# A change to a kernel

A Trainium2 kernel in Tile. Each change is traced through the code before it is run; then its result is given, and at the end why.

## The inputs

From the reference program:

~~~python
D_MODEL = 1024
BATCH = 1
SEQ = 1024
DEPTH = 1
DEC_BATCH = 1
DEC_SEQ = 32
PAST_LEN = 512
CHUNK = 64
Q_BLOCK = 128
PLE_DIM = 256
EPS = 1e-6
A_HEADS = D_MODEL // 128
A_DIM = 64
A_VDIM = 2 * A_DIM
R_HEADS = D_MODEL // 128
R_DK = 64
R_DV = 128
ROPE_BASE = 10000.0
D_FF = -(-8 * D_MODEL // (3 * 256)) * 256
IN_WIDTHS = (
    A_HEADS * 2 * A_DIM,
    A_HEADS * 2 * A_DIM,
    A_HEADS * A_VDIM,
    R_HEADS * R_DK,
    R_HEADS * R_DK,
    R_HEADS * R_DV,
    R_HEADS * R_DV,
    D_MODEL,
    D_MODEL,
)
IN_WIDTH = sum(IN_WIDTHS)
kernel_name = "diffattn_retention_gated_stream_step"
_drawn_inputs = setup_inputs
def setup_inputs(seed: int = 0) -> dict:
    key = jax.random.key(seed)
    ks = jax.random.split(key, 24)
    f32 = jnp.float32
    def nrm(k, shape, s):
        return jax.random.normal(k, shape, f32) * s
    def gain(k, shape):
        return 1.0 + 0.02 * jax.random.normal(k, shape, f32)
    return {
        "x_prompt": nrm(ks[0], (BATCH, SEQ, D_MODEL), 1.0),
        "x_sample": nrm(ks[1], (DEC_BATCH, DEC_SEQ, D_MODEL), 1.0),
        "cache_attn_k": nrm(ks[2], (DEPTH, DEC_BATCH, PAST_LEN, A_HEADS, 2 * A_DIM), 1.0),
        "cache_attn_v": nrm(ks[3], (DEPTH, DEC_BATCH, PAST_LEN, A_HEADS, A_VDIM), 1.0),
        "state_ret": nrm(ks[4], (DEPTH, DEC_BATCH, R_HEADS, R_DK, R_DV), 0.5),
        "p_prompt": nrm(ks[5], (DEPTH, BATCH, SEQ, PLE_DIM), 1.0),
        "p_sample": nrm(ks[6], (DEPTH, DEC_BATCH, DEC_SEQ, PLE_DIM), 1.0),
        "w_in": nrm(ks[7], (DEPTH, D_MODEL, IN_WIDTH), D_MODEL ** -0.5),
        "g_mix_norm": gain(ks[8], (DEPTH, D_MODEL)),
        "g_q_norm": gain(ks[9], (DEPTH, A_DIM)),
        "g_k_norm": gain(ks[10], (DEPTH, A_DIM)),
        "lam_q": nrm(ks[11], (DEPTH, 2, A_DIM), 0.1),
        "lam_k": nrm(ks[12], (DEPTH, 2, A_DIM), 0.1),
        "g_sub_norm": gain(ks[13], (DEPTH, A_VDIM)),
        "g_ret_norm": gain(ks[14], (DEPTH, R_HEADS, R_DV)),
        "w_o": nrm(ks[15], (DEPTH, D_MODEL, D_MODEL), D_MODEL ** -0.5),
        "g_ffn_norm": gain(ks[16], (DEPTH, D_MODEL)),
        "w_ff_gate": nrm(ks[17], (DEPTH, D_MODEL, D_FF), D_MODEL ** -0.5),
        "w_ff_up": nrm(ks[18], (DEPTH, D_MODEL, D_FF), D_MODEL ** -0.5),
        "w_ff_down": nrm(ks[19], (DEPTH, D_FF, D_MODEL), D_FF ** -0.5),
        "g_ple_norm": gain(ks[20], (DEPTH, D_MODEL)),
        "w_ple": nrm(ks[21], (DEPTH, PLE_DIM, D_MODEL), PLE_DIM ** -0.5),
        "w_ple_gate": nrm(ks[22], (DEPTH, D_MODEL, D_MODEL), D_MODEL ** -0.5),
    }
def setup_inputs(seed=0):
    import zlib
    import numpy as np
    out = dict(_drawn_inputs(seed))
    spreads = {}
    factors = {'g_q_norm': 6.523,
     'lam_k': 8.0,
     'g_sub_norm': 6.88,
     'g_ret_norm': 8.0,
     'g_ffn_norm': 4.478,
     'g_ple_norm': 8.0}
    for name, (base, spread) in spreads.items():
        noise = np.random.default_rng([zlib.crc32(name.encode()), seed]).standard_normal(out[name].shape)
        drawn = base * np.exp(spread * noise) if base else spread * noise
        out[name] = __import__('jax').numpy.asarray(drawn.astype(out[name].dtype))
    for name, factor in factors.items():
        out[name] = (out[name] * factor).astype(out[name].dtype)
    return out
~~~

## The kernel

This version passes the check below. Parts that the changes do not touch are left out, as marked.

~~~python
import math
from contextlib import ExitStack
import numpy as np
import concourse.bass as bass
import concourse.bass_isa as bass_isa
import concourse.tile as tile
from concourse import mybir
from concourse._compat import with_exitstack
F32 = mybir.dt.float32
F16 = mybir.dt.float16
BF16 = mybir.dt.bfloat16
I32 = mybir.dt.int32
AF = mybir.ActivationFunctionType
ALU = mybir.AluOpType
AX = mybir.AxisListType
PSUM = bass.MemoryType.PSUM
ABSMAX = bass_isa.ReduceOp.absmax
P = 128
D = 1024
KD = D // P
T = 1056
TP = 1024
TS = 32
NT = 9
H = 8
FF = 2816
NF = FF // P
PAST = 512
CH = 352
NCH = 3
EPS = 1e-6
LAM_INIT = 0.8 - 0.6 * math.exp(-0.3 * 0)
NEG = -3.0e38
LAG = 4
MARGIN = 0.3
def _f(x):
    return float(x)
LAT = 0.13
def V(n, f=1.0, x=0.0):
    return {"V": 0.07 + x + f * n / 960.0}
def S(n, x=0.0):
    return {"S": 0.1 + x + n / 1200.0}
def G(n, x=0.0):
    return {"G": 0.15 + x + 0.0021 * n}
def M(us):
    return {"M": us}
def DM(mb):
    return {"D": mb * 2.9}
def either(*ds):
    out = {}
    for d in ds:
        out.update(d)
    return out
class Flow:
    def __init__(self, buffers):
        self.free = {e: 0.0 for e in "MVSGD"}
        self.buffers = {k: [0.0] * n for k, n in buffers.items()}
        self.waiting = {k: [] for k in buffers}
        self.events, self.sleepers = {}, {}
        self.ready, self.n, self.now = [], 0, 0.0
    def add(self, gen, prio=0, at=None):
        self.n += 1
        self._step([gen, prio, self.n, self.now if at is None else at, None, False], None)
    def _step(self, c, value):
        while True:
# ... lines 66 to 71 left out
            if isinstance(spec, dict):
                if c[5] and "M" not in spec:
                    c[3] += LAT
                elif "M" in spec and not c[5]:
                    c[3] += MARGIN
                c[4], c[5] = spec, "M" in spec
# ... lines 78 to 80 left out
            if kind == "get":
                pool = self.buffers[key]
                if not pool:
                    self.waiting[key].append(c)
                    return
# ... lines 86 to 97 left out
            elif kind == "later":
                self.add(iter_later(*key), c[1], c[3])
            elif kind == "set":
                self.events[key] = c[3]
                t = c[3]
# ... lines 103 to 110 left out
            elif kind == "wait":
                if key not in self.events:
                    self.sleepers.setdefault(key, []).append(c)
                    return
                c[3] = max(c[3], self.events[key])
    def run(self):
        while self.ready:
# ... lines 118 to 128 left out
            self._step(c, e)
        assert not self.sleepers and not any(self.waiting.values())
def iter_later(key, us):
    yield ("delay", us)
    yield ("put", key)
def drain(gen):
    spec = next(gen, None)
    while spec is not None:
        try:
            spec = gen.send(next(iter(spec)) if isinstance(spec, dict) else None)
        except StopIteration:
            return
@with_exitstack
def kernel_body(
# ... lines 143 to 156 left out
    st0: bass.AP,
    rot: bass.AP,
    cst: bass.AP,
    rows: bass.AP,
# ... lines 161 to 167 left out
):
    nc = tc.nc
    DT = tc.tile_pool
# ... lines 171 to 173 left out
    pw_d = dram.tile([KD, P, T], F32, name="pw_d")
    x1_d = dram.tile([KD, P, T], F32, name="x1_d")
    mix_d = dram.tile([H, P, 2, T], F16, name="mix_d")
    def sm(n, tag, bufs=2, dt=F32):
        return small.tile([P, n], dt, tag=tag, name=tag, bufs=bufs)
    def p2of(out, src, n, tag):
        c = sm(n, tag + "c")
        yield V(n)
        nc.vector.tensor_scalar(out=c, in0=src, scalar1=1e-6 if tag == "gn" else 1e-18,
                                scalar2=1e18, op0=ALU.max, op1=ALU.min)
        yield V(n)
        nc.vector.tensor_scalar(out=out.bitcast(I32), in0=c.bitcast(I32), scalar1=0x7F800000,
                                scalar2=None, op0=ALU.bitwise_and)
    cst_sb = const.tile([P, 3, P], F32, name="cst_sb")
# ... lines 188 to 190 left out
    neghalf = const.tile([P, 4], F32, name="neghalf")
    nc.vector.memset(neghalf, -0.5)
    gcol_sb = const.tile([P, 3, KD], F32, name="gcol_sb")
    gS = const.tile([P, 3, KD], F32, name="gS")
    gd = const.tile([P, 3], F32, name="gd")
    mixun = const.tile([P, H], F32, name="mixun")
# ... lines 197 to 199 left out
    def stage():
        return stg.tile([P, 2 * T], F32, tag="st", name="st")
    def wtile():
        return wpool.tile([P, 3 * NF * P], F16, tag="w", name="w")
    def spread_max(amax, n, tag):
# ... lines 205 to 207 left out
        pt = ps_o.tile([P, 512], F32, tag="o", name="mt")
# ... lines 209 to 243 left out
    def weight_scale_now(amax, n, gi, tag):
        g = weight_scale(amax, n, gi, tag)
        try:
            while True:
                next(g)
        except StopIteration as e:
            return e.value
    pending = []
    def step():
        if pending:
            pending.pop(0)()
    def norm_steps(acc, dg, tag, split, late=0):
        pending.extend([lambda: None] * late)
        B = CH // 4
        box = []
        def first():
            ps = pss.tile([P, 512], F32, tag="ss", name="ss")
# ... lines 261 to 272 left out
        def second():
            ps, d = box
            nc.tensor.matmul(out=ps[:, 0:CH], lhsT=ones32[0:B], rhs=d[0:B], start=True, stop=True)
            split(ps[:, 0:CH])
        pending.extend((first, second))
    def split_x(g, xhi, xlo, xf, k, rs, gi):
        nc.vector.scalar_tensor_tensor(out=g, in0=xf, scalar=gS[:, gi, k:k + 1], in1=rs, op0=ALU.mult, op1=ALU.mult)
        nc.scalar.copy(xhi, g)
        eng = nc.gpsimd if k % 2 else nc.vector
        eng.tensor_tensor(out=xlo, in0=g, in1=xhi, op=ALU.subtract)
    def square_sum(pool, xf, k0, k1, acc):
        for k in range(k0, k1):
            sq = acc if k == 0 else pool.tile([P, CH], F32, tag="sq", name="sq")
            nc.scalar.activation(sq, xf(k), AF.Square)
            if k:
                nc.vector.tensor_tensor(out=acc, in0=acc, in1=sq, op=ALU.add)
    ENG = {"V": nc.vector, "S": nc.scalar, "G": nc.gpsimd}
    def copy(e, out, in_):
        (nc.scalar.copy if e == "S" else ENG[e].tensor_copy)(out, in_)
    def load_block_steps(src, w, b, gi, tag, rowf, out, tail=False):
# ... lines 293 to 298 left out
        for q in range(4):
            sq = st[:, 2 * q:2 * q + 2]
            if rowf is not None:
                yield V(512)
                nc.vector.tensor_tensor(out=sq, in0=sq, in1=rowf[:, 2 * q:2 * q + 2].unsqueeze(2).broadcast_to([P, 2, 256]),
# ... lines 304 to 320 left out
    def mm3(ps, wh, wl, ah, al, first, last):
        nc.tensor.matmul(out=ps, lhsT=wh, rhs=ah, start=first, stop=False)
        nc.tensor.matmul(out=ps, lhsT=wh, rhs=al, start=False, stop=False)
        nc.tensor.matmul(out=ps, lhsT=wl, rhs=ah, start=False, stop=last)
    def pair_tile():
        return wtile()[:, 0:KD * 1024].rearrange("p (k a c) -> p k a c", k=KD, a=2), [None, None]
    def load_pair(srcs, gi, tag, rowf=None):
        w, d = pair_tile()
        for b in range(2):
            drain(load_block_steps(srcs[b], w, b, gi, tag, rowf, d, True))
        return w, d
    with ExitStack() as pa:
        xh = xh_pool.tile([P, KD, 2, T], F16, tag="xh", name="xh")
        ca = pa.enter_context(DT(name="ca", bufs=1))
        xs = ca.tile([P, KD, 2 * TS], F16, name="xs")
        id16 = ca.tile([P, P], F16, name="id16")
        mrow = ca.tile([1, P], BF16, name="mrow")
        nc.vector.memset(mrow, 0.0)
        nc.vector.memset(mrow[:, 0:64], 1.0)
        mneg = ca.tile([1, 64], BF16, name="mneg")
        nc.vector.memset(mneg, NEG)
        dec_sb = ca.tile([P, H, 2], F32, name="dec_sb")
        gqk = ca.tile([P, 2, P], F32, name="gqk")
        qkp2 = ca.tile([P, 2], F32, name="qkp2")
        scs = ca.tile([P, 1], F32, name="scs")
        kun = ca.tile([P, 1], F32, name="kun")
        kbound = ca.tile([P, 1], F32, name="kbound")
        lam = ca.tile([P, 1], F32, name="lam")
        nlam = ca.tile([P, 1], F32, name="nlam")
        lsc = ca.tile([P, 1], F32, name="lsc")
        lun = ca.tile([P, 1], F32, name="lun")
        gsub = ca.tile([P, P], F32, name="gsub")
        mb_a = ca.tile([P, 1], F32, name="mb_a")
# ... lines 354 to 359 left out
        cs_sb = hp.tile([P, NT, 2, 32], F32, name="cs_sb")
        kT = hp.tile([P, 3, T], F16, name="kT")
        vh = hp.tile([P, NT, 2, P], F16, name="vh")
        oa = hp.tile([P, NT, P], F32, name="oa")
        qk = hp.tile([P, NT, P], F32, name="qk")
# ... lines 365 to 367 left out
        gsc = ca.tile([P, 3], F32, name="gsc")
        def const_a():
# ... lines 370 to 383 left out
            nc.vector.tensor_scalar(out=gd, in0=gp2, scalar1=_f(2.0 ** -23), scalar2=None, op0=ALU.mult)
            yield ("set", "gsc")
        def const_c():
            yield DM(0.2)
            nc.sync.dma_start(out=cst_sb, in_=cst)
            yield ("delay", 2.0)
            yield ("set", "id")
            yield DM(0.5)
            nc.sync.dma_start(out=gb, in_=gbc)
            yield ("delay", 2.0)
            yield ("set", "gb")
            yield V(P)
            nc.vector.tensor_copy(id16, id32)
        def const_b():
            yield ("get", "th")
            yield ("get", "z")
            rows_sb = wk.tile([P, 3, P], F32, tag="th", name="th").rearrange("p a c -> p (a c)")
            lam_sb = wk.tile([P, 2, P], F32, tag="z", name="z", bufs=3)
# ... lines 402 to 461 left out
            yield ("put", "z")
            yield ("set", "const")
        def norm_x(i):
            R = P if i < NT - 1 else TS
# ... lines 466 to 469 left out
            if i == 2:
                yield DM(0.3)
                nc.sync.dma_start(out=cs_sb, in_=rot)
            yield ("get", "xc")
            xf = xw[:, i % 3 * D:(i % 3 + 1) * D]
# ... lines 475 to 479 left out
            sq = pp_.tile([P, 1024], F32, tag="p", name="xsq")
# ... lines 481 to 504 left out
            for b in range(2):
                yield ("get", "o")
                yield M(0.45)
                pt = ps_o.tile([P, 512], F32, tag="o", name="t").rearrange("p (b c) -> p b c", b=4)[:, :, 0:R]
# ... lines 509 to 521 left out
                yield ("put", "o")
            yield ("set", ("x", i))
        def project(w, ps, i):
            t0 = i * P
# ... lines 526 to 536 left out
        def fold(i, ps):
            if i < NT - 1:
                return ps, "pj"
            yield ("get", "p")
            yield S(512)
            su = pp_.tile([P, 1024], F32, tag="p", name="su")[0:TS, 0:512]
            nc.scalar.copy(su, ps[64:96])
            for j in (1, 0):
                yield V(512)
                nc.vector.tensor_tensor(out=su, in0=ps[TS * j:TS * j + TS], in1=su, op=ALU.add)
            yield ("put", "pj")
            return su, "p"
        def rms_small(ss, R, n, tag):
            yield G(0, 0.5 + 0.2 * n)
            r = sm(n, tag + "r", 6)
            nc.gpsimd.tensor_scalar(out=ss[0:R], in0=ss[0:R], scalar1=EPS, scalar2=None, op0=ALU.add)
            nc.gpsimd.tensor_tensor(out=r[0:R], in0=ss[0:R], in1=neghalf[0:R, 0:n], op=ALU.pow)
            return r
        def prep_head_a(h, w, e):
            yield ("wait", "const")
            for b in range(2):
                yield ("wait", ("w", 0, h, b))
            if h > 1:
                yield ("wait", ("b", h - 2, NT - 1))
            dA = w[1]
            s0 = hp.tile([64, P], F32, tag="s0", name="s0", bufs=2)
            nc.sync.dma_start(out=s0, in_=st0[h])
            gr = hp.tile([P, P], F32, tag="grn", name="grn", bufs=2)
            nc.sync.dma_start(out=gr, in_=grn[h])
            yield V(1, 1.0, 0.08)
            do_p = sm(1, "dop")
            nc.vector.tensor_scalar(out=do_p, in0=dA[1], scalar1=lun, scalar2=_f(2.0 ** 20), op0=ALU.mult, op1=ALU.mult)
            ddec = sm(2, "ddec")
            nc.vector.tensor_scalar(out=ddec, in0=dec_sb[:, h], scalar1=dA[1], scalar2=None, op0=ALU.mult)
            e.update(s0=s0, gr=gr, do_p=do_p, ddec=ddec, S=None)
            yield ("set", ("pa", h))
        def cache_steps(h, dA, e):
            yield ("get", "st")
# ... lines 575 to 617 left out
            kcs = hp.tile([P, 3, PAST], F16, tag="kcs", name="kcs")
            vcs = hp.tile([P, 4, 2, P], F16, tag="vcs", name="vcs")
# ... lines 620 to 632 left out
            yield ("put", "st")
            yield ("set", ("cache", h))
        def attend(key, i, R, q4, sblocks, masked, vblocks, NK, sc_ap, do_ap):
            pm, Z = [], sm(2, "Z", 6)
            nm = sm(2, "nm", 6)
            for m in range(2):
                yield ("get", "sc")
                yield M((2 * NK / 2400.0 + 0.21 * len(sblocks) + 0.1 * masked))
                ps = ps_s.tile([P, 1024], F32, tag="sc", name="sc")
# ... lines 642 to 647 left out
                if m:
                    yield ("put", "q4")
                    yield ("set", ("s",) + key)
                yield V(NK)
                nc.vector.tensor_reduce(out=nm[0:R, m:m + 1], in_=ps[0:R, 0:NK], axis=AX.X, op=ALU.max, negate=True)
# ... lines 653 to 657 left out
                pt = pp_.tile([P, 1024], F32, tag="p", name="p")
# ... lines 659 to 678 left out
            aT = wk.tile([P, 2, 8, P], F16, tag="aT", name="aT")
            for j0 in range(0, nb_, 4):
# ... lines 681 to 683 left out
                pt = ps_o.tile([P, 512], F32, tag="o", name="t").rearrange("p (b c) -> p b c", b=4)
# ... lines 685 to 689 left out
                n, nj = vblocks[js[-1]][0], len(js)
                hi = aT[0:n, 0, j0:j0 + nj, 0:R]
                g = yield either(S(nj * R, 0.05), V(nj * R, 1.0, 0.06))
                if g == "S":
                    nc.scalar.activation(hi, pt[0:n, 0:nj, 0:R], AF.Copy, scale=lsc[0:n])
                else:
                    nc.vector.tensor_scalar(out=hi, in0=pt[0:n, 0:nj, 0:R], scalar1=lsc[0:n], scalar2=None, op0=ALU.mult)
                yield V(nj * R, 1.0, 0.06)
                nc.vector.scalar_tensor_tensor(out=aT[0:n, 1, j0:j0 + nj, 0:R], in0=pt[0:n, 0:nj, 0:R], scalar=lsc[0:n], in1=hi,
                                               op0=ALU.mult, op1=ALU.subtract)
                yield ("put", "o")
            yield ("get", "o")
            yield M(0.165 * nb_)
            po = ps_o.tile([P, 512], F32, tag="o", name="po")[0:R, 0:P]
            for j in range(nb_):
                n, v_hi, v_lo = vblocks[j]
                nc.tensor.matmul(out=po, lhsT=aT[0:n, 0, j, 0:R], rhs=v_hi, start=(j == 0), stop=False)
                nc.tensor.matmul(out=po, lhsT=aT[0:n, 0, j, 0:R], rhs=v_lo, start=False, stop=False)
            for j in range(nb_):
                n, v_hi, v_lo = vblocks[j]
                nc.tensor.matmul(out=po, lhsT=aT[0:n, 1, j, 0:R], rhs=v_hi, start=False, stop=(j == nb_ - 1))
            yield ("put", "aT")
            yield ("set", ("av",) + key)
            yield ("get", "of")
            yield S(P, 0.05)
            of = wk.tile([P, P], F32, tag="of", name="of")
            nc.scalar.activation(of[0:R], po, AF.Copy, scale=dz[0:R])
            yield ("put", "o")
            yield S(P, 0.0)
            sq = wk.tile([P, P], F32, tag="sqj", name="sqj", bufs=1)
            ss = sm(1, "oss", 6)
            nc.scalar.activation(sq[0:R], of[0:R], AF.Square, scale=_f(P ** -0.5), accum_out=ss[0:R])
            r = yield from rms_small(ss, R, 1, "oa")
            if key[0]:
                yield ("wait", ("mx", key[0] - 1, i))
            yield V(P, 1.0, 0.06)
            nc.vector.scalar_tensor_tensor(out=oa[0:R, i], in0=of[0:R], scalar=r[0:R], in1=gsub[0:R],
                                           op0=ALU.mult, op1=ALU.mult)
            yield ("put", "of")
        def rotary(h, i, R, zr):
            zrv = zr.rearrange("p (a b c) -> p a b c", a=2, b=2)
            qkv = qk[:, i].rearrange("p (a b c) -> p a b c", a=2, b=2)
            yield G(128)
            ta = wk.tile([P, 2, 2, 32], F32, tag="ta", name="ta")
            cosb = cs_sb[0:R, i, 0].unsqueeze(1).unsqueeze(1).broadcast_to([R, 2, 2, 32])
            nc.gpsimd.tensor_tensor(out=ta[0:R], in0=zrv[0:R], in1=cosb, op=ALU.mult)
            yield G(128)
            tb = wk.tile([P, 2, 2, 32], F32, tag="tb", name="tb")
            sinb = cs_sb[0:R, i, 1].unsqueeze(1).unsqueeze(1).broadcast_to([R, 2, 2, 32])
            nc.gpsimd.tensor_tensor(out=tb[0:R], in0=zrv[0:R], in1=sinb, op=ALU.mult)
            if h:
                yield ("wait", ("ret", h - 1, i))
            yield G(64)
            nc.gpsimd.tensor_tensor(out=qkv[0:R, :, 0], in0=ta[0:R, :, 0], in1=tb[0:R, :, 1], op=ALU.subtract)
            yield G(64)
            nc.gpsimd.tensor_tensor(out=qkv[0:R, :, 1], in0=ta[0:R, :, 1], in1=tb[0:R, :, 0], op=ALU.add)
        def values(h, i, R, ps, kv, zr, dA, e, buf, key):
            yield ("prio", -1)
            t0 = i * P
            yield S(P, 0.05)
            nc.scalar.activation(kv[0:R, 1], ps[0:R, 256:384], AF.Copy, scale=dA[1][0:R])
            if h and i < NT - 1:
                yield ("wait", ("av", h - 1, NT - 2))
            vs_ = _f(2.0 ** -20) if i < NT - 1 else e["vsc"][0:R]
            yield S(P)
            nc.scalar.activation(vh[0:R, i, 0], ps[0:R, 256:384], AF.Copy, scale=vs_)
            for b in range(2):
                yield S(64, 0.05)
                nc.scalar.activation(zr[0:R, 64 * b:64 * b + 64], ps[0:R, 384 + 64 * b:448 + 64 * b], AF.Copy,
                                     scale=e["ddec"][0:R, b:b + 1])
            yield V(P)
            nc.vector.scalar_tensor_tensor(out=vh[0:R, i, 1], in0=ps[0:R, 256:384], scalar=vs_, in1=vh[0:R, i, 0],
                                           op0=ALU.mult, op1=ALU.subtract)
            yield ("put", buf)
            yield ("prio", 1)
            yield ("set", ("v",) + key)
            yield from rotary(h, i, R, zr)
            yield ("put", "rot")
        def unit_a(h, i, ps, dA, e):
            R = P if i < NT - 1 else TS
            t0 = i * P
            yield ("wait", ("pa", h))
            if i == NT - 1:
                yield ("wait", ("cache", h))
            yield ("prio", -1)
            ps, buf = yield from fold(i, ps)
            yield ("get", "z")
            yield S(256, 0.05)
            z = wk.tile([P, 2, P], F32, tag="z", name="z", bufs=3)
            nc.scalar.activation(z[0:R], ps[0:R, 0:256], AF.Copy, scale=dA[0][0:R])
            yield ("get", "kv")
            kv = wk.tile([P, 2, P], F32, tag="kv", name="kv", bufs=3)
            yield ("get", "rot")
            zr = wk.tile([P, P], F32, tag="zr", name="zr")
            flow.add(values(h, i, R, ps, kv, zr, dA, e, buf, (h, i)), 1)
            yield ("prio", 0)
            zg = z.rearrange("p a (b c) -> p (a b) c", b=2)
            yield ("get", "sqz")
            yield S(256)
            sq = wk.tile([P, 4, 64], F32, tag="sqz", name="sqz")
            nc.scalar.activation(sq[0:R], zg[0:R], AF.Square, scale=0.125)
            yield V(256)
            ss = sm(4, "qss", 6)
            nc.vector.tensor_reduce(out=ss[0:R], in_=sq[0:R], axis=AX.X, op=ALU.add)
            yield ("put", "sqz")
            r = yield from rms_small(ss, R, 4, "qk")
            g = yield either(G(256), V(256))
            ENG[g].tensor_tensor(out=zg[0:R], in0=zg[0:R], in1=r[0:R].unsqueeze(2).broadcast_to([R, 4, 64]), op=ALU.mult)
            g = yield either(G(256), V(256))
            ENG[g].tensor_tensor(out=z[0:R], in0=z[0:R], in1=gqk[0:R], op=ALU.mult)
            yield ("wait", ("v", h, i))
            yield G(128)
            nc.gpsimd.tensor_tensor(out=kv[0:R, 0], in0=z[0:R, 1], in1=kun[0:R].broadcast_to([R, P]), op=ALU.mult)
            nc.sync.dma_start(out=kvo[h, t0:t0 + R], in_=kv[0:R])
            yield ("later", ("kv", 3.0))
            if i == NT - 1:
                yield V(P, 0.5)
                nc.vector.tensor_scalar(out=z[0:R, 1], in0=z[0:R, 1], scalar1=e["kre"][0:R], scalar2=None, op0=ALU.mult)
            yield ("get", "qst")
            yield S(384, 0.1)
            st = wk.tile([P, 5, 2, 64], F16, tag="qst", name="qst")
            zqk = z[0:R].rearrange("p a (m c) -> p a m c", m=2)
            sf = st[0:R].rearrange("p g a c -> p (g a) c")
            nc.scalar.copy(sf[:, 0:4:3], zqk[:, 0])
            nc.scalar.copy(st[0:R, 2:4], zqk[:, 1].unsqueeze(2).broadcast_to([R, 2, 2, 64]))
            yield V(256, 1.0, 0.07)
            nc.vector.tensor_tensor(out=sf[:, 1:3], in0=zqk[:, 0], in1=sf[:, 0:4:3], op=ALU.subtract)
            nc.vector.tensor_tensor(out=st[0:R, 4], in0=zqk[:, 1], in1=st[0:R, 2:4, 0], op=ALU.subtract)
            yield ("put", "z")
            yield ("get", "o")
            yield M(0.28)
            pt = ps_o.tile([P, 1024], F16, tag="o", name="t")
            ptv = pt[:, 0:640].rearrange("p (g c) -> p g c", g=5)
            for g in range(5):
                nc.tensor.transpose(out=ptv[:, g, 0:R], in_=st[0:R, g].rearrange("p a c -> p (a c)"), identity=id16[0:R, 0:R])
            yield ("put", "qst")
            if h and i < NT - 1:
                yield ("wait", ("s", h - 1, NT - 2))
            g = yield either(V(384, 0.5), S(384, -0.09))
            copy(g, kT[:, :, t0:t0 + R], ptv[:, 2:5, 0:R])
            yield ("get", "q4")
            g = yield either(V(256, 0.5), S(256, -0.07))
            q4 = wk.tile([P, 2, P], F16, tag="q4", name="q4")
            copy(g, q4[:, :, 0:R], ptv[:, 0:2, 0:R])
            yield ("put", "o")
            if i < NT - 1:
                if i:
                    yield ("wait", ("k", h, i - 1))
                yield ("set", ("k", h, i))
                NK = t0 + P
                sblocks = [(b0, min(512, NK - b0), kT[:, :, b0:min(b0 + 512, NK)]) for b0 in range(0, NK, 512)]
                yield from attend((h, i), i, R, q4, sblocks, True, [(P, vh[:, j, 0], vh[:, j, 1]) for j in range(i + 1)],
                                  NK, scs, e["do_p"])
            else:
                sblocks = [(0, PAST, e["kcs"]), (PAST, TS, kT[:, :, t0:t0 + TS])]
                vblocks = [(P, e["vcs"][:, j, 0], e["vcs"][:, j, 1]) for j in range(4)]
                vblocks.append((TS, vh[0:TS, i, 0], vh[0:TS, i, 1]))
                yield from attend((h, i), i, R, q4, sblocks, False, vblocks, PAST + TS, e["sc"], e["do_s"])
            yield ("put", "A")
            yield ("set", ("oa", h, i))
        def prep_head_b(h, w, e):
            yield ("wait", ("pa", h))
            for b in range(2):
                yield ("wait", ("w", 1, h, b))
            if h > 1:
                yield ("wait", ("b", h - 2, NT - 1))
            mbr = sm(1, "mbr")
            dB = w[1]
            yield V(128)
            nc.vector.tensor_reduce(out=mbr, in_=e["gr"], axis=AX.X, op=ALU.max, apply_absolute_value=True)
            yield V(1)
            nc.vector.tensor_scalar(out=mbr, in0=mbr, scalar1=dB[0], scalar2=_f(2.0 ** 35), op0=ALU.mult, op1=ALU.mult)
            bd = sm(1, "bd")
            yield V(1)
            nc.vector.tensor_scalar(out=bd, in0=mbr, scalar1=mb_a, scalar2=11.4, op0=ALU.add, op1=ALU.mult)
            bp2 = sm(1, "bp2")
            yield from p2of(bp2, bd, 1, "bd")
            yield V(1)
            nc.vector.tensor_scalar(out=mixun[:, h:h + 1], in0=bp2, scalar1=_f(2.0 ** -14), scalar2=None, op0=ALU.mult)
            smx = sm(1, "smx")
            yield V(1)
            nc.vector.reciprocal(smx, bp2)
            yield V(1)
            nc.vector.tensor_scalar(out=smx, in0=smx, scalar1=8192.0, scalar2=None, op0=ALU.mult)
            hdB = sm(2, "hdB")
            for b in range(2):
                yield V(1)
                nc.vector.tensor_scalar(out=hdB[:, b:b + 1], in0=dB[b], scalar1=0.5, scalar2=None, op0=ALU.mult)
            yield V(P, 0.5)
            nc.vector.tensor_scalar(out=e["gr"], in0=e["gr"], scalar1=hdB[:, 0:1], scalar2=None, op0=ALU.mult)
            e.update(smx=smx, hdB=hdB)
            yield ("set", ("pb", h))
            if h + 1 == H:
                yield ("set", "mixun")
        def retention(h, i, R, vr, e, box):
            yield ("get", "o")
            yield M(0.11)
            pr = ps_o.tile([P, 512], F32, tag="o", name="pr")
            nc.tensor.transpose(out=pr[:, 0:R], in_=qk[0:R, i], identity=id32[0:R, 0:R])
            qT = wk.tile([P, 2, P], F32, tag="qT", name="qT")
            g = yield either(V(128), S(128, -0.06))
            copy(g, qT[64:128, 1, 0:R], pr[0:64, 0:R])
            g = yield either(V(128), S(128, -0.06))
            copy(g, qT[:, 0, 0:R], pr[:, 0:R])
            if 0 < i < NT - 1:
                yield ("wait", ("S", h, i - 1))
            S_in = e["s0"] if i == NT - 1 else e["S"]
            yield ("get", "o")
            yield M(0.7)
            por = ps_o.tile([P, 512], F32, tag="o", name="por")[0:R, 0:P]
            nc.tensor.matmul(out=pr[0:R, 256:256 + R], lhsT=qT[64:128, 0, 0:R], rhs=qT[64:128, 1, 0:R], start=True, stop=True)
            if S_in is not None:
                nc.tensor.matmul(out=por, lhsT=qT[0:64, 0, 0:R], rhs=S_in, start=True, stop=False)
            nc.tensor.matmul(out=pr[0:64, 384:512], lhsT=qk[0:R, i, 64:128], rhs=vr[0:R], start=True, stop=True)
            yield V(128)
            inn = wk.tile([P, P], F32, tag="inn", name="inn")
            nc.vector.tensor_tensor(out=inn[0:R, 0:R], in0=pr[0:R, 256:256 + R], in1=cmask[0:R, 0:R], op=ALU.mult)
            yield M(0.22)
            nc.tensor.matmul(out=por, lhsT=inn[0:R, 0:R], rhs=vr[0:R], start=(S_in is None), stop=True)
            box.append(por)
            yield ("set", ("ret", h, i))
            gT = _f((1.0 - 2.0 ** (-5 - h)) ** R)
            yield V(128)
            Sn = hp.tile([64, P], F32, tag="S", name="S", bufs=3)
            if S_in is None:
                nc.vector.tensor_scalar(out=Sn, in0=pr[0:64, 384:512], scalar1=gT, scalar2=None, op0=ALU.mult)
            else:
                nc.vector.tensor_tensor(out=Sn, in0=S_in, in1=pr[0:64, 384:512], op=ALU.add)
                yield V(128, 0.5)
                nc.vector.tensor_scalar(out=Sn, in0=Sn, scalar1=gT, scalar2=None, op0=ALU.mult)
            yield ("put", "o")
            e["S"] = Sn
            yield ("set", ("S", h, i))
            if i >= NT - 2:
                nc.sync.dma_start(out=ro[i - (NT - 2), h], in_=Sn)
        def unit_b(h, i, ps, dB, e):
            R = P if i < NT - 1 else TS
            t0 = i * P
            yield ("wait", ("pb", h))
            hdB, smx = e["hdB"], e["smx"]
            if i == 0:
                yield ("get", "mix")
                e["mixT"] = hp.tile([P, 2, T], F16, tag="mixT", name="mixT")
            yield ("prio", -1)
            ps, buf = yield from fold(i, ps)
            yield ("get", "ret")
            yield S(P, 0.05)
            vr = wk.tile([P, P], F32, tag="vr", name="vr")
            nc.scalar.activation(vr[0:R], ps[0:R, 0:128], AF.Copy, scale=dB[0][0:R])
            yield ("get", "th")
            yield S(P, 0.05)
            th = wk.tile([P, 3, P], F32, tag="th", name="th")
            nc.scalar.activation(th[0:R, 0], ps[0:R, 128:256], AF.Tanh, scale=hdB[0:R, 0:1])
            yield S(256, 0.05)
            nc.scalar.activation(th[0:R, 1:3], ps[0:R, 256:512].rearrange("p (a c) -> p a c", a=2), AF.Tanh,
                                 scale=hdB[0:R, 1:2])
            yield V(P)
            gu = wk.tile([P, P], F32, tag="gu", name="gu")
            nc.vector.scalar_tensor_tensor(out=gu[0:R], in0=th[0:R, 0], scalar=1.0, in1=ps[0:R, 128:256],
                                           op0=ALU.add, op1=ALU.mult)
            yield ("put", buf)
            yield ("prio", 0)
            box = []
            yield from retention(h, i, R, vr, e, box)
            yield ("put", "ret")
            por = box[0]
            yield S(P, 0.0)
            sq = wk.tile([P, P], F32, tag="sqj", name="sqj", bufs=1)
            ss = sm(1, "rss", 6)
            nc.scalar.activation(sq[0:R], por, AF.Square, scale=_f(P ** -0.5), accum_out=ss[0:R])
            r = yield from rms_small(ss, R, 1, "or")
            yield V(P, 1.0, 0.06)
            of = wk.tile([P, P], F32, tag="orf", name="orf", bufs=3)
            nc.vector.scalar_tensor_tensor(out=of[0:R], in0=por, scalar=r[0:R], in1=e["gr"][0:R], op0=ALU.mult, op1=ALU.mult)
# ... lines 964 to 970 left out
            mx = wk.tile([P, P], F32, tag="mx", name="mx", bufs=3)
            nc.vector.scalar_tensor_tensor(out=mx[0:R], in0=th[0:R, 1], scalar=1.0, in1=oa[0:R, i], op0=ALU.add, op1=ALU.mult)
            yield ("set", ("mx", h, i))
            yield ("put", "th")
            g = yield either(G(P), V(P))
# ... lines 976 to 978 left out
            pt = ps_o.tile([P, 512], F32, tag="o", name="t")[:, 0:R]
# ... lines 980 to 987 left out
            yield ("put", "B")
            yield ("set", ("b", h, i))
            if i == NT - 1:
                nc.sync.dma_start(out=mix_d[h] if h + 1 < H else tail["mixs"][:, h], in_=e["mixT"])
                yield ("delay", 4.0)
                yield ("put", "mix")
        def load_w(h, ab, res, prio, split=False):
            def steps(b0, b1):
                if b0 == 0:
                    yield ("get", "w")
                    res.extend(pair_tile())
                    yield ("set", ("wt", ab, h))
                yield ("wait", ("wt", ab, h))
                for b in range(b0, b1):
                    yield from load_block_steps(win[h, 2 * ab + b], res[0], b, 0, "wAB"[1 + ab], None, res[1])
                    yield ("set", ("w", ab, h, b))
            if split:
                flow.add(steps(0, 1), prio)
                flow.add(steps(1, 2), prio)
            else:
                flow.add(steps(0, 2), prio)
        tail = dict(wos=[None, None])
        def load_wo(b):
            yield ("get", "w")
            yield ("wait", "mixun")
            w, d = pair_tile()
            tail["wos"][b] = w, d
            for j in range(2):
                yield from load_block_steps(wo[2 * b + j], w, j, None, "o", mixun, d)
        def load_ple():
            yield ("get", "w")
            w = wtile()
            parts, ds = [], []
            for n, (src, c, o) in enumerate(((pT, T, 0), (wple, D, 4 * T))):
                t = w[:, o:o + 4 * c].rearrange("p (a k c) -> p a k c", a=2, k=2)
                yield ("get", "st")
                st = stage()[:, 0:2 * c].rearrange("p (k c) -> p k c", k=2)
                yield DM(1.0)
                nc.sync.dma_start(out=st, in_=src)
                yield ("delay", 2.0)
                am4 = sm(4, "wam4", 3)
                cuts = [(k, slice(c // 2 * j, c // 2 * (j + 1))) for k in range(2) for j in range(2)]
                for q, (k, cs) in enumerate(cuts):
                    yield V(c // 2)
                    nc.vector.tensor_reduce(out=am4[:, q:q + 1], in_=st[:, k, cs], axis=AX.X, op=ALU.max, apply_absolute_value=True)
                yield V(4)
                am = sm(1, "wam", 3)
                nc.vector.tensor_reduce(out=am, in_=am4, axis=AX.X, op=ALU.max)
                s, d = yield from weight_scale(am, 1, None, "ple%d" % n, False)
                for k, cs in cuts:
                    yield S(c // 2, 0.08)
                    nc.scalar.activation(t[:, 0, k, cs], st[:, k, cs], AF.Copy, scale=s)
                    yield V(c // 2, 1.0, 0.06)
                    nc.vector.scalar_tensor_tensor(out=t[:, 1, k, cs], in0=st[:, k, cs], scalar=s, in1=t[:, 0, k, cs],
                                                   op0=ALU.mult, op1=ALU.subtract)
                yield ("put", "st")
                parts.append(t)
                ds.append(d)
            yield V(1)
            d = sm(1, "pled")
            nc.vector.tensor_tensor(out=d, in0=ds[0], in1=ds[1], op=ALU.mult)
            tail["ple"] = parts + [d]
            yield ("set", "ple")
        def ple(part):
            yield ("wait", "ple")
            pp16, wp16, pd = tail["ple"]
            for m in range(2 * part, KD, 4):
                for pair in (((m, 0), (m, 1)), ((m + 1, 0), (m + 1, 1)), ((m, 2), (m + 1, 2))):
                    for n, (j, c) in enumerate(pair):
                        yield ("get", "pj")
                        yield M(0.89)
                        pp = ps_j.tile([P, 512], F32, tag="pj", name="pj")[:, 0:CH]
                        js, cs = slice(j * P, (j + 1) * P), slice(c * CH, (c + 1) * CH)
                        for k in range(2):
                            mm3(pp, wp16[:, 0, k, js], wp16[:, 1, k, js], pp16[:, 0, k, cs], pp16[:, 1, k, cs], k == 0, k == 1)
                        if n == 0:
                            yield ("get", "p")
                        g = yield either(S(CH), V(CH))
                        if n == 0:
                            pws = pp_.tile([P, 1024], F32, tag="p", name="pws")[:, 0:2 * CH].rearrange("p (a t) -> p a t", a=2)
                        if g == "S":
                            nc.scalar.activation(pws[:, n], pp, AF.Copy, scale=pd)
                        else:
                            nc.vector.tensor_scalar(out=pws[:, n], in0=pp, scalar1=pd, scalar2=None, op0=ALU.mult)
                        yield ("put", "pj")
                    yield DM(0.35)
                    if c < 2:
                        nc.sync.dma_start(out=pw_d[j, :, 0:2 * CH], in_=pws.rearrange("p a t -> p (a t)"))
                    else:
                        nc.sync.dma_start(out=pw_d[m:m + 2, :, 2 * CH:3 * CH].rearrange("m p t -> p m t"), in_=pws)
                    yield ("later", ("p", 2.2))
        def stream():
            env, wAs, wBs = {}, {0: []}, {}
            flow.add(const_a(), 0)
            flow.add(const_c(), 0)
            flow.add(const_b(), 0)
            load_w(0, 0, wAs[0], 0, True)
            flow.add(norm_x(0), 0)
            for i in range(1, NT):
                flow.add(norm_x(i), 0)
            for s in range(NT * H + LAG):
                h, i = divmod(s, NT)
                if h < H:
                    if i == 0:
                        if h == 0:
                            env[0] = {}
                            flow.add(prep_head_a(0, wAs[0], env[0]), 2)
                        yield ("wait", ("w", 0, h, 0))
                        yield ("wait", ("w", 0, h, 1))
                        wBs[h] = []
                        load_w(h, 1, wBs[h], 4 if h else 2, not h)
                        flow.add(prep_head_b(h, wBs[h], env[h]), 2)
                    if i == (2 if h else 6):
                        flow.add(cache_steps(h, wAs[h][1], env[h]), 4)
                    if i == 4 and h + 1 < H:
                        wAs[h + 1] = []
                        load_w(h + 1, 0, wAs[h + 1], 4 if h else 2, not h)
                        env[h + 1] = {}
                        flow.add(prep_head_a(h + 1, wAs[h + 1], env[h + 1]), 2)
                    if i == 4 and h + 1 == H:
                        flow.add(load_ple(), 4)
                        flow.add(load_wo(0), 5)
                        flow.add(load_wo(1), 5)
                    yield ("get", "A")
                    yield ("get", "pj")
                    if h == 0:
                        yield ("wait", ("x", i))
                    ps = ps_j.tile([P, 512], F32, tag="pj", name="pj")
                    yield from project(wAs[h][0], ps, i)
                    yield ("set", ("pA", s + 1))
                    flow.add(unit_a(h, i, ps, wAs[h][1], env[h]), 0)
                    if i == NT - 1:
                        yield ("put", "w")
                if s == NT * H:
                    flow.add(ple(0), 6)
                    flow.add(ple(1), 6)
                if s >= LAG:
                    h, i = divmod(s - LAG, NT)
                    if i == 0:
                        yield ("wait", ("w", 1, h, 0))
                        yield ("wait", ("w", 1, h, 1))
                    yield ("get", "B")
                    yield ("get", "pj")
                    ps = ps_j.tile([P, 512], F32, tag="pj", name="pj")
                    yield from project(wBs[h][0], ps, i)
                    if (h, i) == (H - 1, NT - 1):
                        tail["mixs"] = xh_pool.tile([P, KD, 2, T], F16, tag="xh", name="mixs")
                        for j in range(H - 1):
                            nc.sync.dma_start(out=tail["mixs"][:, j], in_=mix_d[j])
                    flow.add(unit_b(h, i, ps, wBs[h][1], env[h]), 0)
                    if i == NT - 1:
                        yield ("put", "w")
        flow = Flow(dict(pj=3, sc=1, o=3, p=5, A=5, B=3, w=3, st=2, mix=1, z=3, kv=3, rot=2, sqz=2, qst=2, q4=2, aT=2, of=2,
                         ret=2, th=2, xc=3))
        flow.buffers["w"].pop()
        with tc.manual_schedule(engines={mybir.EngineType.PE, mybir.EngineType.DVE, mybir.EngineType.Activation,
                                         mybir.EngineType.Pool}):
            flow.add(stream(), 3)
            flow.run()
    psb = ctx.enter_context(DT(name="psb", bufs=7, space=PSUM))
    pss = ctx.enter_context(DT(name="pss", bufs=1, space=PSUM))
    def bank():
        return psb.tile([P, 512], F32, tag="ps", name="ps")[:, 0:CH]
    rf = const.tile([P, NF], F32, name="rf")
    def load_gu(jp):
        w = wtile()[:, 0:KD * 1024].rearrange("p (j u a k c) -> p j u a k c", j=2, u=2, a=2, k=KD)
        hds = []
        for jj in range(2):
            j = 2 * jp + jj
            st = stage()[:, 0:KD * 256].rearrange("p (k u c) -> p k u c", k=KD, u=2)
            nc.sync.dma_start(out=st, in_=wgu[j])
            am = sm(2, "gam2", 3)
            nc.vector.tensor_reduce(out=am, in_=st.rearrange("p k g c -> p g k c"), axis=AX.XY, op=ALU.max,
                                    apply_absolute_value=True)
            s, d = weight_scale_now(am, 2, 1, "gu")
            for u in range(2):
                nc.scalar.activation(w[:, jj, u, 0], st[:, :, u], AF.Copy, scale=s[:, u:u + 1])
                nc.vector.scalar_tensor_tensor(out=w[:, jj, u, 1], in0=st[:, :, u], scalar=s[:, u:u + 1],
                                               in1=w[:, jj, u, 0], op0=ALU.mult, op1=ALU.subtract)
            nc.vector.tensor_scalar(out=rf[:, j:j + 1], in0=d[:, 0:1], scalar1=_f(2.0 ** 55), scalar2=d[:, 1:2],
                                    op0=ALU.mult, op1=ALU.mult)
            hd = sm(1, "hdg", 6)
            nc.vector.tensor_scalar(out=hd, in0=d[:, 0:1], scalar1=0.5, scalar2=None, op0=ALU.mult)
            hds.append(hd)
        return w, hds
    def gu_mm(wt, jj, c):
        cs = slice(c * CH, (c + 1) * CH)
        out = []
        for u in range(2):
            ps = bank()
            for k in range(KD):
                mm3(ps, wt[:, jj, u, 0, k], wt[:, jj, u, 1, k], xh1[:, k, 0, cs], xh1[:, k, 1, cs], k == 0, k == KD - 1)
            step()
            out.append(ps)
        return out
    with ExitStack() as pb:
# ... lines 1184 to 1187 left out
        for c in range(NCH):
            c0 = c * CH
            xf = xc.tile([P, KD, CH], F32, tag="xf", name="xf")
            nc.sync.dma_start(out=xf, in_=xT[:, :, c0:c0 + CH])
            acc = wk.tile([P, CH], F32, tag="acc", name="acc")
# ... lines 1193 to 1204 left out
            def split(rs, c0=c0, xf=xf):
                for k in range(KD):
                    split_x(wk.tile([P, CH], F32, tag="sx", name="sx", bufs=4), xh1[:, k, 0, c0:c0 + CH], xh1[:, k, 1, c0:c0 + CH],
                            xf[:, k], k, rs, 1)
            norm_steps(acc, lambda: wk.tile([P, CH], F32, tag="dg", name="dg"), "nb", split, 1)
        nxt = load_gu(0)
        ahead = [gu_mm(nxt[0], 0, c) for c in range(2)]
    with ExitStack() as pc:
        apool = pc.enter_context(DT(name="apool", bufs=1))
        wk = pc.enter_context(DT(name="wkC", bufs=2))
        aT = apool.tile([P, NF, 2, T], F16, name="aT")
        def gu_out(j, c, hd, pg, pu):
            cs = slice(c * CH, (c + 1) * CH)
            th = wk.tile([P, CH], F32, tag="sq", name="th")
            nc.scalar.activation(th, pg, AF.Tanh, scale=hd)
            nc.vector.scalar_tensor_tensor(out=th, in0=th, scalar=1.0, in1=pg, op0=ALU.add, op1=ALU.mult)
            nc.vector.scalar_tensor_tensor(out=th, in0=th, scalar=_f(2.0 ** -45), in1=pu, op0=ALU.mult, op1=ALU.mult)
            hi = aT[:, j, 0, cs]
            nc.scalar.activation(hi, th, AF.Copy, scale=_f(2.0 ** -11))
            nc.vector.scalar_tensor_tensor(out=aT[:, j, 1, cs], in0=hi, scalar=-2048.0, in1=th, op0=ALU.mult, op1=ALU.add)
# ... lines 1225 to 1244 left out
        NP_ = NF // 2
# ... lines 1246 to 1254 left out
        x2 = xh_pool.tile([P, KD, T], F32, tag="xh", name="x2")
        def down(m, c):
            wt, d = dn
            cs = slice(c * CH, (c + 1) * CH)
            ps = bank()
            for j in range(NF):
                nc.tensor.matmul(out=ps, lhsT=wt[:, 0, j], rhs=aT[:, j, 0, cs], start=(j == 0), stop=False)
                nc.tensor.matmul(out=ps, lhsT=wt[:, 1, j], rhs=aT[:, j, 0, cs], start=False, stop=False)
                nc.tensor.matmul(out=ps, lhsT=wt[:, 2, j], rhs=aT[:, j, 1, cs], start=False, stop=(j == NF - 1))
                if j == 5:
                    step()
            nc.vector.scalar_tensor_tensor(out=x2[:, m, cs], in0=ps, scalar=d, in1=x2[:, m, cs], op0=ALU.mult, op1=ALU.add)
        def norm2_sum(pool, c):
            acc = pool.tile([P, CH], F32, tag="acc", name="acc", bufs=1)
            square_sum(pool, lambda k: x2[:, k, c * CH:(c + 1) * CH], 0, KD, acc)
            return acc
        def norm2(pool, acc, xt, c):
            def split(rs):
                for k in range(KD):
                    split_x(pool.tile([P, CH], F32, tag="sq", name="sx"), xt[k // 4][:, k % 4, 0], xt[k // 4][:, k % 4, 1],
                            x2[:, k, c * CH:(c + 1) * CH], k, rs, 2)
            norm_steps(acc, lambda: pool.tile([P, CH], F32, tag="sq", name="dg"), "ne", split)
        def parts(t):
            return t.rearrange("p (k a c) -> p k a c", k=4, a=2)
# ... lines 1279 to 1296 left out
    with ExitStack() as pe:
        wb = pe.enter_context(DT(name="wbE", bufs=1))
        wk = pe.enter_context(DT(name="wkE", bufs=2))
        xts = [xt0] + [[parts(wb.tile([P, 8 * CH], F16, name="xh2_%d%d" % (c, j))) for j in range(2)] for c in (1, 2)]
        for c in range(NCH):
            cs = slice(c * CH, (c + 1) * CH)
            pws = wk.tile([P, KD, CH], F32, tag="pws", name="pws")
# ... lines 1304 to 1306 left out
            for m in range(KD):
# ... lines 1308 to 1316 left out
                th = wk.tile([P, CH], F32, tag="th", name="th")
                nc.scalar.activation(th, ps, AF.Tanh, scale=hdp[:, m // 2:m // 2 + 1])
                nc.vector.scalar_tensor_tensor(out=th, in0=th, scalar=1.0, in1=pws[:, m], op0=ALU.add, op1=ALU.mult)
                yo = wk.tile([P, CH], F32, tag="yo", name="yo", bufs=3)
                nc.vector.scalar_tensor_tensor(out=yo, in0=th, scalar=0.5, in1=x2[:, m, cs], op0=ALU.mult, op1=ALU.add)
                nc.sync.dma_start(out=yT[m, :, cs], in_=yo)
def _tables():
# ... lines 1324 to 1328 left out
    cos, sin = np.cos(ang).astype(f), np.sin(ang).astype(f)
    rot = np.zeros((NT * P, 2, 32), f)
    rot[:T, 0], rot[:T, 1] = cos, sin
    rot = rot.reshape(NT, P, 2, 32).transpose(1, 0, 2, 3)
    dec = np.zeros((P, H, 2), f)
    for h in range(H):
# ... lines 1335 to 1340 left out
    cst[:, 2] = 1.0
    return rot, cst, dec
def _layout(i):
    a = {k: np.asarray(v) for k, v in i.items()}
# ... lines 1345 to 1352 left out
    def col(b, h, n):
        return w[:, :, b + n * h:b + n * h + n]
# ... lines 1355 to 1360 left out
    def cols(m, n):
        k = m.shape[0] // P
        return m.reshape(k, P, m.shape[1] // n, n).transpose(2, 1, 0, 3)
# ... lines 1364 to 1374 left out
    o["st0"] = a["state_ret"][0, 0]
    o["rot"], o["cst"], dec = _tables()
    gq, gk, gs = a["g_q_norm"][0], a["g_k_norm"][0], a["g_sub_norm"][0]
    o["rows"] = np.broadcast_to(np.concatenate([gq, gq, gk, gk, gs])[None], (P, 384))
# ... lines 1379 to 1383 left out
_OUTS = [("yT", (KD, P, T)), ("kvo", (H, T, 2, P)), ("ro", (2, H, 64, P))]
def _assemble(yT, kvo, ro):
    y = yT.reshape(D, T).T
    kv = kvo.transpose(2, 1, 0, 3)
    c = np.ascontiguousarray
    return (c(y[:TP])[None], c(y[TP:])[None],
            c(kv[0, :TP])[None, None], c(kv[1, :TP])[None, None], c(ro[0])[None, None],
            c(kv[0, TP:])[None, None], c(kv[1, TP:])[None, None], c(ro[1])[None, None])
def kernel(**inputs):
# ... lines 1393 to 1398 left out
    for name, a in _layout(inputs).items():
        arrays[f"in_{name}_dram"] = a
        args.append(nc.dram_tensor(f"in_{name}_dram", a.shape, _mybir.dt.from_np(a.dtype), kind="ExternalInput").ap())
    for i, (_, shape) in enumerate(_OUTS):
        args.append(nc.dram_tensor(f"out_{i}_dram", shape, _mybir.dt.float32, kind="ExternalOutput").ap())
# ... lines 1404 to 1408 left out
~~~

## The check

Each version is built for the chip and then run in the instruction-level simulator with its race detector on. The run must end, and the outputs must be finite and agree with the reference within bounds. A version can fail by a data race, a semaphore race, a deadlock, NaN or inf, wrong values, a read of memory that it has not written, or a refusal by the build. The simulator fills memory that was never written with NaN and refuses most reads of bytes that still belong to an earlier tile. Tile gives a tile its slot at its first write; tiles of one tag take their slots in the order in which the code first writes them, while other ready work may be reordered; a deadlock over slots is found when the kernel is built. The race detector takes semaphore waits and drains, with what follows from them, as order. Queue order serves between TensorE's matmuls and transposes, except in the row-tile case below; on another engine it does not order a compute instruction's write after an earlier compute instruction's read, whatever the distance. It also counts as data races, when nothing orders them, two engines on one PSUM bank and 32-partition quadrant, reads included; two matmuls from different row tiles of one tiling mode into one bank and quadrant; and two Pool instructions in which different Q7 cores both read or both write the same 16 partitions, the cores being counted from each operand's start partition. A wait on an engine's compute instruction covers its earlier compute instructions. Most reads of SBUF or PSUM bytes last written under another tensor's name are refused, padding included.

## Change 1, to the kernel above

~~~diff
--- before.py
+++ after.py
@@ -1095,13 +1095,13 @@
                         yield ("wait", ("w", 0, h, 0))
                         yield ("wait", ("w", 0, h, 1))
                         wBs[h] = []
-                        load_w(h, 1, wBs[h], 4 if h else 2, not h)
+                        load_w(h, 1, wBs[h], 2 if h else 2, not h)
                         flow.add(prep_head_b(h, wBs[h], env[h]), 2)
                     if i == (2 if h else 6):
                         flow.add(cache_steps(h, wAs[h][1], env[h]), 4)
                     if i == 4 and h + 1 < H:
                         wAs[h + 1] = []
-                        load_w(h + 1, 0, wAs[h + 1], 4 if h else 2, not h)
+                        load_w(h + 1, 0, wAs[h + 1], 2 if h else 2, not h)
                         env[h + 1] = {}
                         flow.add(prep_head_a(h + 1, wAs[h + 1], env[h + 1]), 2)
                     if i == 4 and h + 1 == H:
~~~

### Trace

1. The diff, in order.
- Hunk line 1: `load_w(h, 1, wBs[h], 4 if h else 2, not h)` becomes priority `2 if h else 2`. For h = 1..7 the B-weight load moves from priority 4 to 2. It touches Flow token "w", the `wpool` tag "w" tile from `pair_tile()`, whatever `load_block_steps` takes, and events ("wt",1,h), ("w",1,h,b).
- Hunk line 2: the same for `load_w(h + 1, 0, ...)` at i == 4, h = 1..6, so the A-weights of heads 2..7. Events ("wt",0,h+1), ("w",0,h+1,b).
- No instruction, operand, shape or pool size is added or removed. The order in which `flow.run()` emits instructions can change.

2. What the priority reaches. `add` stores `prio` in `c[1]`; `("later", ...)` inherits it. The selection in `run`, the rest of "get", "put", and the bodies of `load_block_steps` and `weight_scale` are left out and are not guessed at. For h = 0 both calls give 2 before and after, with `split` True. For h ≥ 1 `split` is False, so a single `steps(0, 2)` loads block 0, then block 1.

3. Can a projection be emitted before its weights? `steps` does `("set", ("w", ab, h, b))` only after `yield from load_block_steps(...)` returns. In `stream`, A-projections stand behind `("wait", ("w", 0, h, 0))` and `("w", 0, h, 1)`. B-projections stand behind `("w", 1, h, 0/1)` at `s - LAG = 9h`. `prep_head_a` and `prep_head_b` wait on the same events before reading `w[1]`. A "wait" parks the generator until the key is in `self.events`, whatever the priority. Writers therefore precede readers in program order, and Tile derives semaphores from that order.

4. Can a weight tile be first written while all its slots are live? The Flow has `w=3`, then `flow.buffers["w"].pop()`, so 2 tokens unless a left-out line returns one. Run with 2:
- start: A0 gets. s=0: B0 gets, pool empty.
- s=4: A1 parks. s=8: put of A0 after its last projection, A1 proceeds.
- s=9: stream waits for ("w",0,1,*), then B1 parks. s=12: B0's i=8 projection, put, B1 proceeds.
- middle, h=4: A4 live from the put at s=35, B4 requested at s=36, B3 put at s=39, A5 requested at s=40, A4 put at s=44.
- last, h=7: s=67 adds `load_ple`, `load_wo(0)`, `load_wo(1)`; puts at s=71 and s=75.
With 2 tokens there are three late requests against two printed puts, which would trip the final assert. The passing code therefore returns a third token in an unprinted line. Every request sits at the start or at a fixed `s` in `stream`, every printed put at a fixed `s`, and every printed put follows the last projection reading that tile. The token count bounds live tiles at any priority.

5. The stage tag "st", `st=2`. Users in the Flow are `cache_steps` (priority 4, get then put), `load_ple` (get then put) and, by its `st[:, ...]` slices, `load_block_steps`. Weight loads now outrank or underrank the cache work, depending on the unseen sense of priority. Could a cycle form? `unit_a(h, 8)` waits on ("cache", h), and a load holds its "w" token before it needs a stage. In the printed lines no holder of "st" asks for "w", so a load holding "st" is not blocked by the weight pool. Waits inside `cache_steps` are left out.

6. Small tiles without tokens. Do scale tiles get a slot while earlier ones still have later readers? The scales `dA = w[1]`, `dB` come from `weight_scale`, with `load_block_steps` given tag "A"/"B". dA of head h is read by `unit_a(h, ·)` and `values`, up to i = 8. A(h+1) may be created while these still run, and faster loading shortens the gap. How far ahead is bounded: A(h+2) is requested only at s = 9(h+1)+4. By then tokens `A=5` have forced `unit_a(h, 8)`, started at s = 9h+8, five steps earlier, close to its end; the load is added just before the get at that step. Its dA reads come at the unit's start, in `z` and `values`. At most about two heads' scales overlap. The request point is unchanged by the diff, but `bufs` of those tags is unseen. Scratch "wam4"/"wam" has 3 bufs against at most 2 stage holders.

7. Other shared tiles. `s0`, `grn`, `dop`, `ddec`, `smx`, `hdB` (2 bufs) are guarded by `("wait", ("b", h - 2, NT - 1))`. `kT`, `vh`, `qk`, `oa` are guarded by "s", "av", "ret", "mx". `mixT` has token "mix". These are events, so a shifted timeline keeps their order. `ta`, `tb`, `inn`, `qT` fall under tokens "rot" and "ret". `either` picks may flip: each offers PSUM reads only to V or S, and G only for SBUF operands. The Trainium skill, "PSUM — Partial Sum Buffer", states GpSimd cannot touch PSUM and that two engines on one bank and quadrant collide. Tile serializes same-bank pairs of engines within a tile, whichever engine is picked.

8. Values. The arithmetic per tile is the same; engine choice covers copies and elementwise fp32 operations.

9. Weighing. No fault certain on every schedule was found. The possible one is a slot deadlock at build on an untokened small tag inside the unseen loaders. The riskiest moved access is the earlier write of the "w" tile and its scales, closed by `yield ("get", "w")` and the put after the i = 8 projection. The forecast is a pass.

Verdict before the run: it passes the check (chance of passing: 85 in 100).

### Result

The version produced NaN or inf.

~~~text
NonfiniteError: pr_2735 has 2048 nan elements, 100%
~~~

## Trying a fix

The 2048 NaN elements match 64 x 32: the read `pr[0:64, 0:R]` by `copy(g, qT[64:128, 1, 0:R], ...)` at i = 8, where R = TS = 32. `pr` is the transpose of `qk[0:R, i]`, which only `rotary` writes, and no printed line orders `retention` after it. `unit_a(0, 8)` waits for ("cache", 0) before it starts `values` and `rotary`, yet A=5 lets the stream reach s = 12 and add `unit_b(0, 8)`. The first hunk puts the B load of head 1 at priority 2, likely ahead of the priority 4 `cache_steps(0)`, so the transpose is emitted before row block 8 of `qk` is ever written. In later heads the same slip would read old data. The repair must supply an event from the end of `rotary` to `retention`; this covers every head, and changing priorities would only move the timing.

~~~diff
--- before.py
+++ after.py
@@ -744,4 +744,5 @@
             yield G(64)
             nc.gpsimd.tensor_tensor(out=qkv[0:R, :, 1], in0=ta[0:R, :, 1], in1=tb[0:R, :, 0], op=ALU.add)
+            yield ("set", ("rotary", h, i))
         def values(h, i, R, ps, kv, zr, dA, e, buf, key):
             yield ("prio", -1)
@@ -883,4 +884,5 @@
                 yield ("set", "mixun")
         def retention(h, i, R, vr, e, box):
+            yield ("wait", ("rotary", h, i))
             yield ("get", "o")
             yield M(0.11)
~~~

Both writes of `qk[:, i]` now precede the transpose in program order, so Tile can wait on them. The wait holds "B", "ret" and "th", but no "o" or "pj", and the printed path to `rotary` asks for none of the held tokens. The remaining risks are a left-out get of "th" in `cache_steps`, which could close a cycle, and a second ordering by timing, such as the reuse of `kcs` across heads. Both seem less likely than a pass. Chance of passing: 82 in 100.

The patched version passed the check.

The pass confirms that the missing order between `rotary` and `retention` was the fault, and the patch cures it; the patched version was not run on a chip. Each hunk's share and the delay of `cache_steps`, a guess at left-out lines, stay unproven. Both hunks stay, and no overlap that was correct is given up. "The wait holds "B", "ret" and "th"" leaves out "mix", which the head also holds. Whether `kcs` needs a like event is unseen.

## Why change 1 failed

The deciding rule comes from the code: emission order is program order, and Tile synchronises that order. In the passing kernel only modelled timing, `LAG = 4` with the old priorities, protected the read of `qk`; ("v", h, i) is set before `yield from rotary`, so it could not. A chip would be harmed too: the transpose reads stale SBUF, which feeds `por` and `Sn`.

The trace in hindsight. Step 7 went wrong: "`kT`, `vh`, `qk`, `oa` are guarded by "s", "av", "ret", "mx". [...] These are events, so a shifted timeline keeps their order." Those four waits only keep a write behind the previous head's reads. The step assumed they also put each read behind its own write, but no event was set after `rotary`, and `retention` opened with `("get", "o")`. Step 5 saw `unit_a(h, 8)` waiting on ("cache", h) but asked only about cycles, not delay.

Step 6 is also false: `A=5` lets the units of s = 9h+8 to 9h+12 all be open, so nothing forces `unit_a(h, 8)` near its end before the get at s = 9h+13. The same count shows `unit_b(0, 8)` at s = 12 can overtake it. The slot deadlock suspected in step 9 arose in neither the failing nor the patched version. Step 9 also named the earlier write of the "w" tile as the riskiest moved access, where it was the read of `qk` in `retention`.

To carry over. When a change shifts priorities in a generator-driven emitter, check for each shared buffer that something other than timing puts the reader after its own writer, such as an event, a token or their sequence in one generator, and not only that the writer waits for the previous reader. In such an emitter, a fixed lag between a producer and a consumer in separate generators is timing, not order.
